# A change to a kernel

A Trainium2 kernel in raw Bass. Each change is traced through the code before it is run; then its result is given, and at the end why.

## The inputs

From the reference program:

~~~python
D_MODEL = 1024
BATCH = 1
SEQ = 256
DEPTH = 2
D_FF = 2816
N_NORMS = 6
EPS = 1e-6
HEAD_DIM = 64
CONV_CH = 512
CONV_K = 31
SWA_HQ = 8
SWA_HKV = 2
SWA_G = SWA_HQ // SWA_HKV
WINDOW = 128
BLK = 128
FOX_H = 16
AB_IN = 2 * CONV_CH + SWA_HQ * HEAD_DIM + 2 * SWA_HKV * HEAD_DIM
AB_OUT = CONV_CH + SWA_HQ * HEAD_DIM
FOX_IN = 3 * FOX_H * HEAD_DIM + FOX_H
FOX_OUT = FOX_H * HEAD_DIM
NEG = -1e30
CHUNK = 64
N_A_LAYERS = DEPTH // 2
N_B_LAYERS = DEPTH - N_A_LAYERS
A_HEADS = 8
A_DQK = D_MODEL // 16
A_DV = D_MODEL // 8
A_QK = A_HEADS * A_DQK
A_V = A_HEADS * A_DV
A_IN = 2 * A_QK + 2 * A_V + 2 * A_HEADS
B_HEADS = 16
B_DH = D_MODEL // B_HEADS
B_DIM = B_HEADS * B_DH
LEFT_CHUNKS = 8
BAND = (LEFT_CHUNKS + 1) * CHUNK
MAX_REL = 256
N_REL = 2 * MAX_REL + 1
D_FF_2 = -(-8 * D_MODEL // (3 * 256)) * 256
NEG_INIT = -1e30
_drawn_inputs = setup_inputs
def setup_inputs(seed=0):
    out = dict(first_inputs(seed))
    for name, value in second_inputs(seed + 1).items():
        if name != "x":
            out[name + "_2"] = value
    return out
def setup_inputs(seed=0):
    import zlib
    import numpy as np
    out = dict(_drawn_inputs(seed))
    spreads = {}
    factors = {'a_g_head_2': 4.106, 'b_rel_bias_2': 8.0, 'kv_norm_g_2': 5.711}
    for name, (base, spread) in spreads.items():
        noise = np.random.default_rng([zlib.crc32(name.encode()), seed]).standard_normal(out[name].shape)
        drawn = base * np.exp(spread * noise) if base else spread * noise
        out[name] = __import__('jax').numpy.asarray(drawn.astype(out[name].dtype))
    for name, factor in factors.items():
        out[name] = (out[name] * factor).astype(out[name].dtype)
    return out
~~~

## The kernel

This version passes the check below. Parts that the changes do not touch are left out, as marked.

~~~python
import itertools
from contextlib import ExitStack
import concourse.bass as bass
from concourse import mybir
F32 = mybir.dt.float32
F32R = mybir.dt.float32r
BF16 = mybir.dt.bfloat16
ALU = mybir.AluOpType
ACT = mybir.ActivationFunctionType
AX_X = mybir.AxisListType.X
P = 128
S = 256
T = S // P
# ... lines 14 to 20 left out
CH = 512
CB = CH // P
TAPS = 31
EPS = 1e-6
NEG = -1e30
DH = 64
# ... lines 27 to 30 left out
SWA, FOX, MLSTM, REL = range(4)
HEADS = {SWA: 8, FOX: 16, MLSTM: 8, REL: 16}
PAIRS = {m: n // 2 for m, n in HEADS.items()}
PAIR0 = {SWA: 0, FOX: 4, MLSTM: 12, REL: 16}
AUG0 = {FOX: 0, MLSTM: 8}
AHEAD = {SWA: 2, FOX: 2, MLSTM: 1, REL: 2}
EARLY = {FOX: "q1", MLSTM: "v1", REL: "q1"}
SEGMENTS = ((0, 0, 0), (P, 1, 0), (2 * P, 1, 1))
O_PAIR0 = {SWA: 0, FOX: 4, REL: 12}
O_BLOCK = {SWA: 4, FOX: 0, REL: 0}
# ... lines 41 to 49 stand in the diff
        nonlocal piece
        steps.append(dict(kind=kind, piece=piece, n=n_pieces, **more))
        piece += n_pieces
    def ffn(index, pre_g, post_g, block):
        add("pre", g=pre_g)
        add("ffn", 2 * NC + NC, index=index, block=block)
# ... lines 56 to 58 left out
        for form, what, n in chunks:
# ... lines 60 to 98 left out
    turns = 0
# ... lines 100 to 123 left out
def program(nc, A, out):
# ... lines 125 to 127 left out
    with ExitStack() as ctx:
        def sb(name, shape, dt=F32):
            return ctx.enter_context(nc.sbuf_tensor(name, shape, dt))
        def sem(name):
            return ctx.enter_context(nc.semaphore(name))
# ... lines 133 to 147 left out
        epst = sb("epst", [P, 1])
# ... lines 149 to 157 left out
        ident = sb("ident", [P, P])
        ones = sb("ones", [P, P])
        upper = sb("upper", [P, P])
        mean_w = sb("mean_w", [P, P])
# ... lines 162 to 171 left out
        qs = sb("qs", [P, 8, S])
        kt = sb("kt", [P, 8, S])
        dist = kt[:, 0:2, :].rearrange("p a b -> p (a b)")[:, 0:3 * P]
# ... lines 175 to 185 stand in the diff
        zw = sb("zw", [P, KB, 32])
        by_32 = sb("by_32", [P, 32])
# ... lines 188 to 203 left out
        prob = [shared[:, i * 6 * P:(i + 1) * 6 * P].rearrange("p (e n) -> p e n", e=2) for i in range(3)]
# ... lines 205 to 210 left out
        rmass = sb("rmass", [P, 48, T])
        hs_ms = sb("hs_ms", [P, T, 8])
        hs_r = sb("hs_r", [P, T, 8])
        ps = ctx.enter_context(nc.psum_tensor("ps", [P, 8, 512], F32))
        y_bank = lambda t: ps[:, 2 * t:2 * t + 2, :]
        GU_BANKS = {0: (4, 6), 1: (5, 7)}
        GU_LAST, GU_LOOP = (4, 5), 4
# ... lines 218 to 225 left out
        small_landed = sem("small_landed")
# ... lines 227 to 230 left out
        consts_made = sem("consts_made")
# ... lines 232 to 260 left out
        by_32_made = sem("by_32_made")
        lf_step = sem("lf_step")
# ... lines 263 to 268 stand in the diff
        squared = sem("squared")
        var_made = sem("var_made")
        conv_rstd = sem("conv_rstd")
# ... lines 272 to 275 left out
        qk_made = sem("qk_made")
        rel_masked = sem("rel_masked")
# ... lines 278 to 284 stand in the diff
        o_hi_made = sem("o_hi_made")
        o_lo_made = sem("o_lo_made")
# ... lines 287 to 305 left out
        def proj_source(s):
            m, what = s["mixer"], s["what"]
            if what in ("kv", "z"):
                return IN_W[m], IN_COL[m, what]
            part, at = what[0], int(what[1])
# ... lines 311 to 338 left out
        def _(sp):
            def piece(p, pairs, more=0):
# ... lines 341 to 343 left out
                for dst, src in pairs(raw[slot]):
                    sp.dma_start(dst, src).then_inc(raw_landed[slot], 16)
# ... lines 346 to 412 left out
        def _(pool):
            def spread(v, n=P):
                return v.partition_broadcast(n)
            def gate_columns(m):
                pool.dma_start(zw[:, :, 0:16], rows(IN_W[m], 0, KB, IN_COL[m, "z"], 16)).then_inc(zw_landed, 16)
                bias = A["fox_b_f"][0] if m == FOX else A["a_b_gate_2"][0]
                pool.dma_start(z_bias[:, :], spread(bias)).then_inc(zw_landed, 16)
            n_const = 0
            def const(ins):
                nonlocal n_const
                n_const += 1
                ins.then_inc(consts_made, 1)
            def select(m, pattern, base, mult, fill, op=ALU.not_equal):
                pool.wait_ge(consts_made, n_const)
# ... lines 427 to 432 left out
            def gain_load(u):
                s = gained[u]
                if u >= 2:
                    last = gained[u - 2]
                    if last["kind"] == "post":
                        pool.wait_ge(normed_y, 4 * (last["at_normed"] + 1))
                    else:
                        pool.wait_ge(xn_made, 4 * (last["at"] + 1))
# ... lines 441 to 457 left out
            for h in range(8):
                pool.wait_ge(consts_made, n_const)
                const(nc.gpsimd.tensor_scalar(alibi_b[:, h, :], dist[:, :], -2.0 ** -(h + 1), None, ALU.mult))
            select(alibi_b[:, :, 0:P], [[0, 8], [-1, P]], 0, 1, NEG, ALU.is_ge)
            select(alibi_b[:, :, P:3 * P], [[0, 8], [-1, S]], P, 1, NEG, ALU.is_ge)
            select(alibi_b[:, :, P:3 * P], [[0, 8], [1, S]], -1, -1, NEG, ALU.is_ge)
# ... lines 464 to 469 stand in the diff
            gain_load(1)
            pool.dma_start(conv_rows[0:TAPS, :], A["conv_w"][0]).then_inc(small_landed, 16)
# ... lines 472 to 477 stand in the diff
                    ahead = gained[u + 2]
                    if ahead.get("loads") == MLSTM:
                        pool.wait_ge(gates_made, GATES[FOX] + 1)
                        pool.wait_ge(lf_made, 1)
                        gate_columns(MLSTM)
                        pool.wait_ge(x_added, 4 * ahead["post"]["at"])
                        pool.dma_start(og_gain, spread(A["a_g_head_2"][0])).then_inc(og_landed, 16)
                    if ahead.get("loads") == REL:
                        pool.wait_ge(hs_made, T * HEADS[MLSTM])
                        table = A["b_rel_bias_2"]
                        pool.dma_start(mx[:, :, :], bass.AP(table.tensor, table.offset + MAX_REL_1 - (P - 1),
                                                            [[1, P], [N_REL, 16], [1, S]])).then_inc(rel_landed, 16)
# ... lines 490 to 495 stand in the diff
            def link(ins):
                nonlocal n_step
                n_step += 1
                ins.then_inc(act_step, 1)
            def linked():
                if n_step:
                    act.wait_ge(act_step, n_step)
            def hi(p, more=0, more_landed=0):
# ... lines 504 to 507 left out
                nc.scalar.copy(w_hi[slot][:, :], raw[slot][:, :]).then_inc(hi_made, 1)
            hi_upto, hi_skip = next_splits(hi)
            def root(src, ln, dst, eps_tile, made):
# ... lines 511 to 513 left out
                nc.scalar.activation(dst, ln, ACT.Exp, scale=-0.5).then_inc(made, 1)
# ... lines 515 to 529 left out
            def pre_square(s, t):
                if s["post"]:
                    act.wait_ge(x_added, 4 * s["post"]["at"] + 2 * t + 2)
# ... lines 533 to 538 left out
            def turn(s, *groups):
                for g in groups:
# ... lines 541 to 544 left out
                    nc.scalar.copy(xt_hi[:, 4 * half:4 * half + 4, t * P:(t + 1) * P],
                                   ps[:, bank, :].rearrange("p (k n) -> p k n", k=4)).then_inc(xt_hi_made, 1)
# ... lines 547 to 625 left out
            def proj(s):
                m, form, what, b0 = s["mixer"], s["form"], s["what"], half_of(s)
                last = s["piece"] + s["n"] - 1
                if what == "a0":
                    act.wait_ge(conv_turned, 1)
# ... lines 631 to 647 left out
                if s["n"]:
                    act.wait_ge(piece_used, last + 1)
                if form == "feature":
                    blocks = ps[:, b0:b0 + 4, 0:S]
                    if what[0] == "a":
                        at = 2 * int(what[1])
                        nc.scalar.copy(a_in[:, at:at + 2, :], ps[:, b0:b0 + 2, 0:S])
                        done = nc.scalar.activation(a_gate[:, at:at + 2, :], ps[:, b0 + 2:b0 + 4, 0:S],
                                                    ACT.Sigmoid)
                    elif what[0] == "k":
                        at = 4 * int(what[1])
                        done = nc.scalar.copy(kt[:, at:at + 4, :], blocks)
                    elif m == SWA:
                        for odd in range(2):
                            r = slice(64 * odd, 64 * odd + 64)
                            for kv in range(2):
                                done = nc.scalar.mul(qs[64 * kv:64 * kv + 64, odd:4:2, :],
                                                     ps[r, b0 + 2 * kv:b0 + 2 * kv + 2, 0:S], DH ** -0.5)
                    else:
                        at = 4 * int(what[1])
                        done = nc.scalar.mul(qs[:, at:at + 4, :], blocks, DH ** -0.5)
                elif form == "token":
                    at = 512 * int(what[1])
                    if what[0] == "v":
                        done = nc.scalar.copy(vt[:, :, at:at + 512], ps[:, b0:b0 + 2, :])
                    else:
# ... lines 674 to 680 stand in the diff
                    nc.scalar.copy(z_rows, ps[:, b0, 0:S]).then_inc(z_rows_made, 1)
                    act.wait_ge(gates_made, GATES[m] + 2)
                    done = nc.scalar.copy(z[:, :, :], ps[:, b0 + 1, 0:32].rearrange("p (t c) -> p t c", t=T))
                elif form == "sums":
                    act.wait_ge(gates_made, GATES[m] + 3)
                    done = nc.scalar.copy(c_rows[:, :], ps[:, b0, 0:S])
                done.then_inc(proj_read, 1)
# ... lines 688 to 697 left out
            def probs(m, u):
# ... lines 699 to 705 left out
                if m == SWA:
                    for e in range(2):
                        nc.scalar.activation(em[:, h + e, :], ntop[:, h + e, :], ACT.Exp,
                                             bias=sinks[:, u + 4 * e:u + 4 * e + 1])
                for e in range(2):
                    for q in range(T):
                        cols = slice(P * q, P * q + P * (q + 1))
                        sums = {} if m == MLSTM else dict(accum_out=mass[:, h + e, q:q + 1])
                        src = prob[u % 3][:, e, cols] if m == REL else ps[:, bank0 + e, cols]
# ... lines 715 to 728 stand in the diff
            def values_hi(m, u):
                act.wait_ge(o_made, PAIR0[m] + u + 1)
                nc.scalar.copy(xt_hi[:, O_BLOCK[m] + u, :], ps[:, 6 + u % 2, 0:S]).then_inc(o_hi_made, 1)
            def mix(s):
                m = s["mixer"]
                U, p = PAIRS[m], s["piece"]
                if m == SWA:
# ... lines 736 to 747 stand in the diff
                if m == MLSTM:
                    turn(s, 0, 1)
# ... lines 750 to 757 left out
                if m in (FOX, REL):
                    hi_upto(p + RING)
# ... lines 760 to 773 stand in the diff
                        for b in (2 * g, 2 * g + 1):
                            link(nc.scalar.activation(a_sq[:, b, :], a_in[:, b, :], ACT.Silu,
                                                      bias=conv_cols[:, b, TAPS + 2:TAPS + 3],
                                                      scale=conv_cols[:, b, TAPS + 1:TAPS + 2]))
                        linked()
                        nc.scalar.copy(xt_hi[:, two, :], a_sq[:, two, :]).then_inc(conv_hi, 1)
                    nc.scalar.preload_act_table_set(TABLES)
            def pair_squares(u):
# ... lines 782 to 795 left out
                if u % 2:
                    act.wait_ge(hs_sq, u + 1)
                    four = slice(2 * u - 2, 2 * u + 2)
                    link(nc.scalar.activation(hs_ms[:, :, four], hs_ms[:, :, four], ACT.Ln, bias=epst[:, 0:1],
                                              scale=1.0 / P))
# ... lines 801 to 805 left out
            act.dma_start(x[:, 0, :], A["x"][0, 0:P, :]).then_inc(x_landed[0], 16)
            nc.scalar.preload_act_table_set(TABLES)
            act.wait_ge(consts_made, 4)
# ... lines 809 to 824 left out
        def _(dve):
            n_step = 0
            def link(ins):
                nonlocal n_step
                n_step += 1
                ins.then_inc(dve_step, 1)
            def linked():
                if n_step:
                    dve.wait_ge(dve_step, n_step)
# ... lines 834 to 931 left out
            def ffn(s):
                f, p = s["index"], s["piece"]
                def hidden_lo(src, odd):
                    nc.vector.tensor_tensor(ht_lo[odd][:, :, :], src, ht_hi[odd][:, :, :].bitcast(F32),
                                            ALU.subtract).then_inc(ht_lo_made, 1)
                r_wide = r_row[:, :].rearrange("p (k n) -> p k n", k=1).to_broadcast([P, 2, S])
                def chunk_(c, odd, more=0, pieces=True, banks=None):
# ... lines 939 to 947 left out
                    else:
                        summed = 2 * (NC - 3) * f + 2 * (c - 2)
                        dve.wait_ge(gu_copied, (NC - 3) * f + c - 1)
                        for n, dst in enumerate((sg, hid)):
                            if n == 1:
                                dve.wait_ge(ht_lo_made, NC * f + c)
                            two = slice(GU_LOOP + 2 * n, GU_LOOP + 2 * n + 2)
                            nc.vector.tensor_tensor(dst[:, :, :], ps[:, two, 0:S], gu_part[:, 2 * n:2 * n + 2, :],
                                                    ALU.add).then_inc(gu_summed, 1)
# ... lines 957 to 964 left out
                    nc.vector.tensor_tensor(hid[:, :, :], hid[:, :, :], sg[:, :, :], ALU.mult).then_inc(hid_made, 1)
# ... lines 966 to 971 left out
                for t in range(T):
                    dve.wait_ge(silu_made, (NC + 1) * f + t + 1)
                    nc.vector.scalar_tensor_tensor(out=hid[:, t, :], in0=ps[:, GU_BANKS[0][t], FC:2 * FC],
                                                   scalar=rstd[:, t:t + 1], in1=sg[:, t, :],
                                                   op0=ALU.mult, op1=ALU.mult).then_inc(hid_made, 1)
# ... lines 977 to 988 left out
                    chunk_(c + 1, 1, 3 * c)
                chunk_(NC - 1, 0, pieces=False, banks=GU_LAST)
# ... lines 991 to 1005 stand in the diff
                        ins.then_inc(conv_made, 1)
            def proj(s):
                m, form, what = s["mixer"], s["form"], s["what"]
                last = s["piece"] + s["n"] - 1
                after = steps[steps.index(s) + 1]
                if after["kind"] == "again":
                    lo_upto(last + RING - 2)
                    turn(after, 0, 1)
                    lo_upto(last + RING - 1)
                    turn(after, 2, 3)
                if what == EARLY.get(m):
                    lo_upto(last)
# ... lines 1018 to 1037 stand in the diff
                    dve.wait_ge(zw_landed, 32 * (1 + (m == MLSTM)))
                    for t in range(T):
                        ins = nc.vector.tensor_tensor(z[:, t, :], z[:, t, :], z_bias[:, :], ALU.add)
                    ins.then_inc(lf_step, 1)
                    dve.wait_ge(lf_step, base + 1)
                    nc.vector.scalar_tensor_tensor(out=z_neg[:, :, :], in0=z[:, :, :], scalar=-1.0, in1=z[:, :, :],
                                                   op0=ALU.mult, op1=ALU.min).then_inc(lf_step, 1)
# ... lines 1045 to 1065 left out
                    for sign in range(2):
                        for part in range(1, 3):
                            at = 24 * sign + 8 * part
# ... lines 1069 to 1102 left out
            def pair_bias(u):
                nc.vector.tensor_scalar(aug_h[u % 2][:, :], aug_q[:, :], head_rows[:, u:u + 1], None,
                                        ALU.mult).then_inc(aug_made, 1)
            def tops(m, u):
# ... lines 1107 to 1109 left out
                if m == REL:
# ... lines 1111 to 1114 left out
                    for e in range(2):
                        for q in range(T):
                            cols = slice(P * q, P * q + P * (q + 1))
                            bias = mx[:, 2 * u + e, P - 1::-1] if q == 0 else mx[:, 2 * u + e, ::-1]
# ... lines 1119 to 1135 left out
            def values_lo(m, u):
                dve.wait_ge(o_hi_made, O_PAIR0[m] + u + 1)
                kb = O_BLOCK[m] + u
                nc.vector.tensor_tensor(xt_lo[:, kb, :], ps[:, 6 + u % 2, 0:S], xt_hi[:, kb, :].bitcast(F32),
                                        ALU.subtract).then_inc(o_lo_made, 1)
            def hs(u):
                n = PAIR0[MLSTM] + u
                dve.wait_ge(o_made, n + 1)
                for e in range(2):
                    j = 2 * u + e
                    for t in range(T):
                        nc.vector.scalar_tensor_tensor(
                            out=xn[:, t, j * P:(j + 1) * P], in0=ps[:, 6 + u % 2, e * S + t * P:e * S + (t + 1) * P],
                            scalar=rmass[:, 2 * n + e, t:t + 1], in1=o_gate[:, t, j * P:(j + 1) * P],
                            op0=ALU.mult, op1=ALU.mult).then_inc(hs_made, 1)
            def mix(s):
                m = s["mixer"]
                U, p = PAIRS[m], s["piece"]
# ... lines 1154 to 1177 stand in the diff
                    gated(1)
                    lo_upto(p + RING - 1)
# ... lines 1180 to 1189 left out
            def gated(half):
                dve.wait_ge(hs_made, T * 4 * (half + 1))
                dve.wait_ge(hs_rstd, half + 1)
                for t in range(T):
                    by_head = half_cols(xn, t, half).rearrange("p (h n) -> p h n", h=4)
                    r = hs_r[:, t, 4 * half:4 * half + 4].unsqueeze(2).to_broadcast([P, 4, P])
                    nc.vector.tensor_tensor(by_head, by_head, r, ALU.mult).then_inc(hs_gated, 1)
            def normalise(m, u):
                n, h = PAIR0[m] + u, 2 * (PAIR0[m] + u)
                two = slice(h, h + 2)
                dve.wait_ge(prob_made, n + 1)
                pr = prob[u % 3]
                if m == MLSTM:
                    dve.wait_ge(qk_made, u + 1)
                    for e in range(2):
                        for q in range(T):
                            cols = slice(P * q, P * q + P * (q + 1))
                            ins = nc.vector.scalar_tensor_tensor(out=pr[:, e, cols], in0=ps[:, 2 + e, cols],
                                                                 scalar=1.0, in1=pr[:, e, cols], op0=ALU.mult,
                                                                 op1=ALU.mult, accum_out=mass[:, h + e, q:q + 1])
                    ins.then_inc(prob_normed, 1)
                    dve.wait_ge(prob_normed, n + 1)
                    link(nc.vector.scalar_tensor_tensor(out=mass2[:, two, :], in0=mass[:, two, :], scalar=-1.0,
                                                        in1=mass[:, two, :], op0=ALU.mult, op1=ALU.max))
                    linked()
                    link(nc.vector.tensor_tensor(top[:, two, :], mass2[:, two, :], em[:, two, :], ALU.max))
                    linked()
                    link(nc.vector.reciprocal(rmass[:, two, :], top[:, two, :]))
                    linked()
                    return
                total = mass
                if m == SWA:
# ... lines 1222 to 1252 stand in the diff
                                            ALU.subtract).then_inc(conv_lo, 1)
            def row_masks():
                dve.wait_ge(consts_made, 2)
                half = ident[:, :].rearrange("p (e r) -> p e r", e=2)[:, :, 0:48]
                link(nc.vector.reduce_sum(head_pick[:, :, :], half.rearrange("p e (x c) -> p e c x", c=8), AX_X))
                link(nc.vector.reduce_sum(part_pick[:, :, :], half.rearrange("p e (x c) -> p e x c", c=8), AX_X))
# ... lines 1259 to 1264 left out
                linked()
                nc.vector.reduce_sum(by_32[:, :], ident[:, :].rearrange("p (g c) -> p c g", g=4), AX_X)\
                    .then_inc(by_32_made, 1)
            row_masks()
            for s in steps:
                k = s["kind"]
# ... lines 1271 to 1277 stand in the diff
                elif k == "again":
                    lo_upto(s["piece"] + RING - 1)
# ... lines 1280 to 1288 left out
        def _(pe):
# ... lines 1290 to 1308 left out
            def turn(s, *groups):
                for g in groups:
                    t, half, bank = group_place(s, g)
                    if s["kind"] == "mix":
                        pe.wait_ge(hs_gated, g + 1)
                    else:
                        pe.wait_ge(xn_made, 4 * s["at"] + g + 1)
# ... lines 1316 to 1356 left out
            def ffn(s):
# ... lines 1358 to 1409 left out
                if f == 0:
                    pe.wait_ge(consts_made, N_ONES)
# ... lines 1412 to 1433 left out
            def z_by_token(m, b0):
                pe.wait_ge(by_32_made, 1)
# ... lines 1436 to 1440 left out
            def proj(s):
                m, form, what, b0, p = s["mixer"], s["form"], s["what"], half_of(s), s["piece"]
                if s["chunk"] >= 2:
                    pe.wait_ge(proj_read, s["chunk"] - 1)
                if what == "v0":
                    first_product(s, (b0, b0 + 1), False)
                    return
                n = steps.index(s)
# ... lines 1449 to 1461 stand in the diff
                    for n, (first, xs) in enumerate(itertools.product((0, 4), (xt_hi, xt_lo))):
                        for g in range(4):
                            ins = nc.tensor.matmul(ps[32 * g:32 * g + 32, b0, 0:S], zw[:, first + g, :],
                                                   xs[:, first + g, :].bitcast(F32), start=n == 0, stop=n == 3)
                    ins.then_inc(gates_made, 1)
                elif form == "sums":
                    pe.wait_ge(lf_made, 1 + (m == MLSTM))
                    last = m != MLSTM
# ... lines 1470 to 1489 left out
                else:
                    for half in range(2):
# ... lines 1492 to 1496 left out
                        for two, k in ((two, k) for two in ((0, 2) if by_two else (0,)) for k in range(4)):
# ... lines 1498 to 1501 left out
                            cols = slice(512 * k, 512 * (k + 1))
# ... lines 1503 to 1508 left out
                            else:
                                ins = threes([(ps[:, b0 + b, 0:S], xt_hi[:, kb, :], xt_lo[:, kb, :],
                                               wh[:, b * P:(b + 1) * P], wl[:, b * P:(b + 1) * P], *ends)
                                              for b in range(two, two + 2 if by_two else 4)], stands="w")
# ... lines 1513 to 1516 left out
                        if half == 0 and what == EARLY.get(m):
# ... lines 1518 to 1523 stand in the diff
                if u >= AHEAD[m]:
                    if m == REL:
# ... lines 1526 to 1545 left out
                if m == MLSTM:
                    products(aug_h[u % 2], aug_k, 0, False, True).then_inc(scores_made, 1)
                    if u >= 1:
                        pe.wait_ge(prob_normed, n)
                    products(qs[:, u, :], kt[:, kb, :], 2, True, True).then_inc(qk_made, 1)
# ... lines 1551 to 1555 left out
            def turn_probs(s, u):
# ... lines 1557 to 1562 left out
                pe.wait_ge(prob_normed, n + 1)
# ... lines 1564 to 1568 left out
            def values(m, u):
                pe.wait_ge(prob_t_made, PAIR0[m] + u + 1)
                seg = lambda e, g: prob_t[u % 2][:, e, g * P:(g + 1) * P]
                mm = nc.tensor.matmul
                if m == MLSTM:
                    if u >= 2:
                        pe.wait_ge(hs_sq, u - 1)
                    for e in range(2):
                        v = lambda key: vt[:, key, (2 * u + e) * P:(2 * u + e + 1) * P]
                        o = ps[:, 6 + u % 2, e * S:(e + 1) * S]
                        mm(o[:, 0:P], seg(e, 0), v(0), start=True, stop=True)
                        mm(o[:, P:S], seg(e, 1), v(0), start=True, stop=False)
                        ins = mm(o[:, P:S], seg(e, 2), v(1), start=False, stop=True)
                else:
                    if u >= 2:
                        pe.wait_ge(o_lo_made, O_PAIR0[m] + u - 1)
# ... lines 1585 to 1592 stand in the diff
                U = PAIRS[m]
                if m == SWA:
# ... lines 1595 to 1600 stand in the diff
                    if m in (FOX, REL) and k == U - 1:
# ... lines 1602 to 1610 stand in the diff
                    values(m, U - 1)
                    pe.wait_ge(xt_lo_made, 4 * s["turn"] + 2)
                    out_piece(s["out"], 0)
                    turn(s, 2, 3)
                    out_piece(s["out"], 1)
                elif m == SWA:
                    values(m, U - 1)
                else:
                    pe.wait_ge(prob_made, PAIR0[m] + U)
                    out_piece(s["out"], 0, [1])
                    values(m, U - 1)
                    out_piece(s["out"], 1)
# ... lines 1623 to 1638 stand in the diff
                for t in tiles:
                    ins = half_product(ps[:, 2 * t + n, :], q, half, t, (4 * half, None))
                if t == T - 1:
                    ins.then_inc(piece_used, 1)
            def out_(s):
# ... lines 1644 to 1651 left out
                pre = steps[steps.index(s) + 2]
# ... lines 1653 to 1665 left out
            pe.wait_ge(consts_made, 2)
            for s in steps:
# ... lines 1668 to 1677 left out
                elif k == "mix":
                    pe.wait_ge(consts_made, N_CONST)
# ... lines 1680 to 1702 left out
~~~

## The check

Each version is built for the chip and then run in the instruction-level simulator with its race detector on. The run must end, and the outputs must be finite and agree with the reference within bounds. A version can fail by a data race, a semaphore race, a deadlock, NaN or inf, wrong values, a read of memory that it has not written, or a refusal by the build. The simulator fills memory that was never written with NaN and refuses most reads of bytes that still belong to an earlier tile.

## Change 1, to the kernel above

~~~diff
--- before.py
+++ after.py
@@ -41,9 +41,11 @@
 GATES = {FOX: 0, MLSTM: 3}
 LF_STEPS = 4
 MAX_REL_1 = 256
-N_CONST = 29
+N_CONST = 30
 N_ONES = 5
-TAPS_AT = (5, 2, 5, 5, 5, 5)
+PHASES = 4
+TURNS = 8
+PE_CB = 2
 def plan():
     steps, piece = [], 0
     def add(kind, n_pieces=0, **more):
@@ -175,11 +177,16 @@
         vt = sb("vt", [P, T, D])
         mx = sb("mx", [P, 16, S])
         a_in = mx[:, 0:4, :]
-        a_gate = mx[:, 4:8, :]
-        acc = mx[:, 8:12, :]
-        a_sq = mx[:, 12:16, :]
-        a_pad = sb("a_pad", [P, CB, TAPS - 1 + S])
-        conv_rows = sb("conv_rows", [TAPS + 3, CH])
+        acc = mx[:, 4:8, :]
+        a_sq = mx[:, 8:12, :]
+        a_gate = mx[:, 12:16, :]
+        a_pad = sb("a_pad", [P, CB - PE_CB, TAPS - 1 + S])
+        a_phases = mx[:, 6:15, :].rearrange("p a b -> p (a b)")[:, 0:PE_CB * 4 * (TAPS - 1 + S)]\
+            .rearrange("p (b c n) -> p b c n", b=PE_CB, c=4)
+        conv_stand = vt[:, :, :].rearrange("p t n -> p (t n)").rearrange("p (g n) -> p g n", n=32)
+        conv_phases = qs[0:TURNS, 0:4, :].rearrange("p a b -> p (a b)")
+        v_swa = qs[:, 4, :].rearrange("p (t n) -> p t n", t=T)
+        conv_rows = kt[0:TAPS + 3, 4:6, :].rearrange("p a b -> p (a b)")
         conv_cols = sb("conv_cols", [P, CB, TAPS + 3])
         o_gate = mx[:, 0:8, :].rearrange("p a b -> p (a b)").rearrange("p (t n) -> p t n", t=T)
         og_gain = kt[:, 4:8, :].rearrange("p a b -> p (a b)")
@@ -263,6 +270,10 @@
         conv_turned = sem("conv_turned")
         a_made = sem("a_made")
         conv_ready = sem("conv_ready")
+        conv_stands = sem("conv_stands")
+        phases_padded = sem("phases_padded")
+        conv_spread = sem("conv_spread")
+        conv_summed = sem("conv_summed")
         conv_made = sem("conv_made")
         mean_made = sem("mean_made")
         centered = sem("centered")
@@ -278,7 +289,6 @@
         top_made = sem("top_made")
         prob_made = sem("prob_made")
         prob_normed = sem("prob_normed")
-        rmass_made = sem("rmass_made")
         prob_turned = sem("prob_turned")
         prob_t_made = sem("prob_t_made")
         o_made = sem("o_made")
@@ -464,6 +474,7 @@
             const(nc.gpsimd.memset(lf[:, :, :], 0.0))
             const(nc.gpsimd.memset(ig[:, :, :], 0.0))
             const(nc.gpsimd.memset(a_pad[:, :, :], 0.0))
+            const(nc.gpsimd.memset(conv_phases, 0.0))
             const(nc.gpsimd.memset(zw[:, :, 16:32], 0.0))
             assert n_const == N_CONST, n_const
             pool.wait_ge(raw_landed[1], 32)
@@ -472,6 +483,13 @@
             for n, name in enumerate(("conv_b", "conv_ln_g", "conv_ln_b")):
                 pool.dma_start(conv_rows[TAPS + n:TAPS + n + 1, :], A[name]).then_inc(small_landed, 16)
             pool.dma_start(sinks[:, :], spread(A["swa_sinks"][0])).then_inc(small_landed, 16)
+            pool.wait_ge(consts_made, N_CONST)
+            late = A["conv_w"][0][:, (CB - PE_CB) * P:CH]
+            for n in range(PHASES):
+                turns = len(range(n, TAPS, PHASES))
+                by_group = conv_phases[0:turns, :].rearrange("q (g s c) -> q g s c", s=PHASES, c=32)
+                pool.dma_start(by_group[:, :, n, :], late[n:TAPS:PHASES, :].rearrange("q (g c) -> q g c", c=32))\
+                    .then_inc(small_landed, 16)
             gate_columns(FOX)
             for u, s in enumerate(gained):
                 if u + 2 < len(gained):
@@ -490,6 +508,16 @@
                         pool.wait_ge(rel_landed, 16)
                         nc.gpsimd.memset(mx[0:64, :, 0:64], NEG).then_inc(rel_masked, 1)
                     gain_load(u + 2)
+                    if s["kind"] == "pre" and s["whole"]:
+                        pool.wait_ge(a_made, 2)
+                        for pad in (slice(0, TAPS - 1), slice(S + TAPS - PHASES, S + TAPS - 1)):
+                            nc.gpsimd.memset(a_phases[:, :, :, pad], 0.0).then_inc(phases_padded, 1)
+                        pool.wait_ge(phases_padded, 2)
+                        for c in range(4):
+                            for n in range(PHASES):
+                                at = TAPS - 1 - n
+                                pool.dma_start(a_phases[32 * n:32 * n + 32, :, c, at:at + S],
+                                               a_in[32 * c:32 * c + 32, CB - PE_CB:CB, :]).then_inc(conv_spread, 16)
         @block.scalar
         def _(act):
             n_step = 0
@@ -674,7 +702,7 @@
                         done = nc.scalar.activation(o_gate[:, :, at:at + 512], ps[:, b0:b0 + 2, :], ACT.Sigmoid)
                 elif form == "both":
                     nc.scalar.copy(kt[:, 0, :], ps[:, b0, 0:S])
-                    done = nc.scalar.copy(vt[:, :, 0:P], ps[:, b0 + 2:b0 + 4, 0:P])
+                    done = nc.scalar.copy(v_swa, ps[:, b0 + 2:b0 + 4, 0:P])
                 elif form == "gates":
                     act.wait_ge(gates_made, GATES[m] + 1)
                     linked()
@@ -715,14 +743,6 @@
                         done = nc.scalar.activation(prob[u % 3][:, e, cols], src, ACT.Exp,
                                                     bias=ntop[:, h + e, q:q + 1], **sums)
                 done.then_inc(prob_made, 1)
-            def swa_normalise(u):
-                act.wait_ge(rmass_made, u + 1)
-                for e in range(2):
-                    for q in range(T):
-                        cols = slice(P * q, P * q + P * (q + 1))
-                        pr = prob[u % 3][:, e, cols]
-                        done = nc.scalar.activation(pr, pr, ACT.Copy, scale=rmass[:, 2 * u + e, q:q + 1])
-                done.then_inc(prob_normed, 1)
             def turned_probs(m, u):
                 act.wait_ge(prob_turned, PAIR0[m] + u + 1)
                 nc.scalar.copy(prob_t[u % 2][:, :, :], ps[:, 4:6, 0:3 * P]).then_inc(prob_t_made, 1)
@@ -736,12 +756,22 @@
                     for u in range(AHEAD[m]):
                         probs(m, u)
                 for k in range(U):
-                    if m == SWA:
-                        swa_normalise(k)
                     if m != MLSTM and k >= 2:
                         values_hi(m, k - 2)
                     if AHEAD[m] <= k + 1 < U:
                         probs(m, k + 1)
+                    if m == SWA and k == 1:
+                        for g in range(2):
+                            act.wait_ge(centered, g + 1)
+                            nc.scalar.activation(a_sq[:, 2 * g:2 * g + 2, :], a_in[:, 2 * g:2 * g + 2, :], ACT.Square)\
+                                .then_inc(squared, 1)
+                    if m == SWA and k == 3:
+                        act.wait_ge(var_made, 1)
+                        link(nc.scalar.activation(a_gate[:, 0, :].rearrange("p (t n) -> p t n", t=T),
+                                                  ps[:, 4:6, 3 * P:4 * P], ACT.Ln, bias=epst[:, 0:1]))
+                        linked()
+                        nc.scalar.activation(a_gate[:, 1, :], a_gate[:, 0, :], ACT.Exp, scale=-0.5)\
+                            .then_inc(conv_rstd, 1)
                     turned_probs(m, k)
                     if m == MLSTM and k >= 1:
                         pair_squares(k - 1)
@@ -760,14 +790,6 @@
                 if m == SWA:
                     hi_upto(s["piece"] + RING)
                     twos = [slice(2 * g, 2 * g + 2) for g in range(2)]
-                    for g, two in enumerate(twos):
-                        act.wait_ge(centered, g + 1)
-                        nc.scalar.activation(a_sq[:, two, :], a_in[:, two, :], ACT.Square).then_inc(squared, 1)
-                    act.wait_ge(var_made, 1)
-                    link(nc.scalar.activation(a_gate[:, 0, :], ps[:, 5, 0:S], ACT.Ln, bias=epst[:, 0:1]))
-                    linked()
-                    nc.scalar.activation(a_gate[:, 1, :], a_gate[:, 0, :], ACT.Exp, scale=-0.5)\
-                        .then_inc(conv_rstd, 1)
                     nc.scalar.preload_act_table_set(SILU_TABLES)
                     for g, two in enumerate(twos):
                         act.wait_ge(conv_normed, g + 1)
@@ -991,15 +1013,14 @@
                 end = p + 3 * NC
                 lo_skip(end)
                 lo_upto(end)
-            def taps(group, first, last):
-                n0, b0 = 2 * TAPS * group, 2 * group
+            def taps(first, last):
                 for j in range(first, last):
-                    for b in range(b0, b0 + 2):
+                    for b in range(CB - PE_CB):
                         if j == 0:
                             ins = nc.vector.tensor_scalar(acc[:, b, :], a_pad[:, b, 0:S], conv_cols[:, b, 0:1],
                                                           conv_cols[:, b, TAPS:TAPS + 1], ALU.mult, ALU.add)
                         else:
-                            dve.wait_ge(conv_made, n0 + 2 * j + (b - b0) - 1)
+                            dve.wait_ge(conv_made, 2 * j + b - 1)
                             ins = nc.vector.scalar_tensor_tensor(
                                 out=acc[:, b, :], in0=a_pad[:, b, j:j + S], scalar=conv_cols[:, b, j:j + 1],
                                 in1=acc[:, b, :], op0=ALU.mult, op1=ALU.add)
@@ -1018,20 +1039,23 @@
                     for u in range(AHEAD[m]):
                         tops(m, u)
                 lo_upto(last + RING - (after["kind"] != "proj"))
+                if what == "a0":
+                    dve.wait_ge(consts_made, N_CONST)
+                    dve.wait_ge(by_32_made, 1)
+                    dve.wait_ge(conv_turned, 1)
+                    n = 4 * PE_CB * TURNS
+                    nc.vector.tensor_tensor(conv_stand, ps[:, 7, S:S + n].unsqueeze(2).to_broadcast([P, n, 32]),
+                                            by_32[:, :].unsqueeze(1).to_broadcast([P, n, 32]), ALU.mult)\
+                        .then_inc(conv_stands, 1)
                 if what[0] == "a":
                     group = int(what[1])
                     dve.wait_ge(proj_read, s["chunk"] + 1)
                     two = slice(2 * group, 2 * group + 2)
-                    nc.vector.tensor_tensor(a_pad[:, two, TAPS - 1:], a_in[:, two, :], a_gate[:, two, :],
-                                            ALU.mult).then_inc(a_made, 1)
-                    dve.wait_ge(a_made, group + 1)
+                    gated_a = a_in[:, two, :] if group else a_pad[:, :, TAPS - 1:]
+                    nc.vector.tensor_tensor(gated_a, a_in[:, two, :], a_gate[:, two, :], ALU.mult).then_inc(a_made, 1)
+                    dve.wait_ge(a_made, 1)
                     dve.wait_ge(conv_ready, 1)
-                    if group == 0:
-                        taps(0, 0, 14)
-                    else:
-                        taps(0, 14, TAPS)
-                if what == "kv":
-                    taps(1, 0, TAPS_AT[0])
+                    taps(*((0, 14), (14, TAPS))[group])
                 if form == "gates":
                     base = LF_STEPS * (m == MLSTM)
                     dve.wait_ge(proj_read, s["chunk"] + 1)
@@ -1154,24 +1178,29 @@
                 if m == SWA:
                     for u in range(AHEAD[m]):
                         tops(m, u)
-                    taps(1, TAPS_AT[0], sum(TAPS_AT[:2]))
                 for k in range(U):
                     if m == MLSTM:
                         normalise(m, k)
                     if AHEAD[m] <= k + 1 < U:
                         tops(m, k + 1)
-                    if m == SWA:
-                        normalise(m, k)
                     if m != MLSTM and k >= 2:
                         values_lo(m, k - 2)
-                    if m in (FOX, REL):
+                    if m in (SWA, FOX, REL):
                         normalise(m, k)
                     if m == MLSTM and k == 3:
                         gated(0)
                     if m == MLSTM and k >= 1:
                         hs(k - 1)
-                    if m == SWA:
-                        taps(1, sum(TAPS_AT[:k + 2]), sum(TAPS_AT[:k + 3]))
+                    if m == SWA and k == 0:
+                        dve.wait_ge(conv_summed, 1)
+                        for b in range(PE_CB):
+                            at = CB - PE_CB + b
+                            nc.vector.tensor_scalar(acc[:, at, :], ps[:, 6, b * S:(b + 1) * S],
+                                                    conv_cols[:, at, TAPS:TAPS + 1], None, ALU.add).then_inc(conv_made, 1)
+                    if m == SWA and k == 1:
+                        conv_center()
+                    if m == SWA and k == 3:
+                        conv_scale()
                 if m == MLSTM:
                     turn(s, 0, 1)
                     hs(U - 1)
@@ -1222,31 +1251,28 @@
                     link(nc.vector.tensor_tensor(mass2[:, two, :], mass[:, two, :], em[:, two, :], ALU.add))
                     linked()
                     total = mass2
-                ins = nc.vector.reciprocal(rmass[:, two, :], total[:, two, :])
-                if m == SWA:
-                    ins.then_inc(rmass_made, 1)
-                    return
-                link(ins)
+                link(nc.vector.reciprocal(rmass[:, two, :], total[:, two, :]))
                 linked()
                 for q in range(T):
                     cols = slice(P * q, P * q + P * (q + 1))
                     ins = nc.vector.tensor_tensor(pr[:, :, cols], pr[:, :, cols],
                                                   rmass[:, two, q:q + 1].to_broadcast([P, 2, P * (q + 1)]), ALU.mult)
                 ins.then_inc(prob_normed, 1)
-            def conv_end():
-                taps(1, sum(TAPS_AT), TAPS)
+            twos = [slice(2 * g, 2 * g + 2) for g in range(2)]
+            def conv_center():
                 dve.wait_ge(mean_made, 1)
-                twos = [slice(2 * g, 2 * g + 2) for g in range(2)]
+                mean = ps[:, 4:6, 3 * P:4 * P].unsqueeze(1).to_broadcast([P, 2, T, P])
                 for two in twos:
-                    nc.vector.tensor_tensor(a_in[:, two, :], acc[:, two, :],
-                                            ps[:, 4:5, 0:S].to_broadcast([P, 2, S]), ALU.subtract)\
-                        .then_inc(centered, 1)
+                    by_tile = [v[:, two, :].rearrange("p b (t n) -> p b t n", t=T) for v in (a_in, acc)]
+                    nc.vector.tensor_tensor(by_tile[0], by_tile[1], mean, ALU.subtract).then_inc(centered, 1)
+            def conv_scale():
                 dve.wait_ge(conv_rstd, 1)
                 for g, two in enumerate(twos):
                     dve.wait_ge(centered, g + 1)
                     nc.vector.tensor_tensor(a_in[:, two, :], a_in[:, two, :],
                                             a_gate[:, 1:2, :].to_broadcast([P, 2, S]), ALU.mult)\
                         .then_inc(conv_normed, 1)
+            def conv_end():
                 for g, two in enumerate(twos):
                     dve.wait_ge(conv_hi, g + 1)
                     nc.vector.tensor_tensor(xt_lo[:, two, :], a_sq[:, two, :], xt_hi[:, two, :].bitcast(F32),
@@ -1271,7 +1297,7 @@
                 if k in ("pre", "final"):
                     if k == "pre" and s["stat"] == 1:
                         dve.wait_ge(consts_made, N_CONST)
-                        dve.wait_ge(small_landed, 16 * 5)
+                        dve.wait_ge(small_landed, 16 * 9)
                         nc.vector.tensor_scalar(neg_sinks[:, :, :], sinks[:, :].rearrange("p (e u) -> p u e", e=2),
                                                 -1.0, None, ALU.mult)
                     norms(s)
@@ -1449,13 +1475,18 @@
                 after, twice = steps[n + 1], steps[n - 1]["kind"] == "again"
                 pe.wait_ge(xt_lo_made, 4 * (s["after_turn"] + 1) - 2 * twice)
                 if what == "a0":
-                    pe.wait_ge(small_landed, 16 * 5)
+                    pe.wait_ge(small_landed, 16 * 9)
                     for b in range(CB):
                         ins = nc.tensor.transpose(ps[:, 7, b * (TAPS + 3):(b + 1) * (TAPS + 3)],
                                                   conv_rows[:, b * P:(b + 1) * P], ident[0:TAPS + 3, 0:TAPS + 3])
+                    for g in range(4 * PE_CB):
+                        ins = nc.tensor.matmul(ps[:, 7, S + TURNS * g:S + TURNS * g + TURNS],
+                                               conv_phases[:, P * g:P * (g + 1)], ident[0:TURNS, 0:TURNS],
+                                               start=True, stop=True)
                     ins.then_inc(conv_turned, 1)
                 if what == "a1":
                     pe.wait_ge(conv_ready, 1)
+                    pe.wait_ge(conv_stands, 1)
                 if form == "gates":
                     pe.wait_ge(consts_made, N_CONST)
                     pe.wait_ge(zw_landed, 32 * (1 + (m == MLSTM)))
@@ -1518,6 +1549,16 @@
                             pe.wait_ge(proj_read, s["chunk"])
                             for u in range(AHEAD[m]):
                                 scores(m, u)
+            def conv_late():
+                pe.wait_ge(conv_spread, 16 * 4 * PHASES)
+                for b in range(PE_CB):
+                    for q in range(TURNS):
+                        for c in range(4):
+                            g, at = 4 * b + c, PHASES * q
+                            ins = nc.tensor.matmul(ps[32 * c:32 * c + 32, 6, b * S:(b + 1) * S],
+                                                   conv_stand[:, TURNS * g + q, :], a_phases[:, b, c, at:at + S],
+                                                   start=q == 0, stop=q == TURNS - 1)
+                ins.then_inc(conv_summed, 1)
             def scores(m, u):
                 n, kb = PAIR0[m] + u, 0 if m == SWA else u
                 bank0 = 0 if m == MLSTM else 2 * (u % 2)
@@ -1585,8 +1626,9 @@
                     for c, qt, key in SEGMENTS:
                         for e in range(2):
                             c0 = (e if m == SWA else 2 * u + e) * DH
+                            v = v_swa if m == SWA else vt
                             ins = mm(ps[64 * e:64 * e + 64, 6 + u % 2, qt * P:(qt + 1) * P],
-                                     vt[:, key, c0:c0 + DH], seg(e, c // P), start=key == 0, stop=key == qt)
+                                     v[:, key, c0:c0 + DH], seg(e, c // P), start=key == 0, stop=key == qt)
                 ins.then_inc(o_made, 1)
             def mix(s):
                 m = s["mixer"]
@@ -1595,6 +1637,7 @@
                     pe.wait_ge(proj_read, chunks_before(s))
                     for u in range(AHEAD[m]):
                         scores(m, u)
+                    conv_late()
                 for k in range(U):
                     if k + AHEAD[m] < U:
                         scores(m, k + AHEAD[m])
@@ -1602,9 +1645,15 @@
                         pe.wait_ge(prob_made, PAIR0[m] + U - 1)
                         pe.wait_ge(o_lo_made, O_PAIR0[m] + 4)
                         out_piece(s["out"], 0, [0])
+                    if m == SWA and k == 1:
+                        pe.wait_ge(conv_made, 2 * TAPS + PE_CB)
+                        over_channels(acc).then_inc(mean_made, 1)
                     turn_probs(s, k)
                     if k >= 1:
                         values(m, k - 1)
+                    if m == SWA and k == 2:
+                        pe.wait_ge(squared, 2)
+                        over_channels(a_sq).then_inc(var_made, 1)
                 if m == MLSTM:
                     pe.wait_ge(prob_made, PAIR0[m] + U)
                     turn(s, 0, 1)
@@ -1623,16 +1672,13 @@
                 if m == SWA:
                     pe.wait_ge(o_lo_made, O_PAIR0[m] + PAIRS[m])
                     out_piece(s["out"], 0)
-                    for t, (made, bank, src) in enumerate(((mean_made, 4, acc), (var_made, 5, a_sq))):
-                        for b in range(CB):
-                            if t == 0:
-                                pe.wait_ge(conv_made, 2 * TAPS * (b // 2 + 1))
-                            else:
-                                pe.wait_ge(squared, b // 2 + 1)
-                            ins = nc.tensor.matmul(ps[:, bank, 0:S], mean_w[:, :], src[:, b, :], start=b == 0,
-                                                   stop=b == CB - 1)
-                        ins.then_inc(made, 1)
-                        out_piece(s["out"], 1, [t])
+                    out_piece(s["out"], 1)
+            def over_channels(src):
+                for t in range(T):
+                    for b in range(CB):
+                        ins = nc.tensor.matmul(ps[:, 4 + t, 3 * P:4 * P], mean_w[:, :], src[:, b, t * P:(t + 1) * P],
+                                               start=b == 0, stop=b == CB - 1)
+                return ins
             def out_piece(s, n, tiles=range(T)):
                 q, half = s["piece"] + n, out_half(s, n)
                 split(q)
~~~

### Trace

1. Hunks in diff order.
- Constants: N_CONST 30, PHASES 4, TURNS 8, PE_CB 2; TAPS_AT is gone.
- Buffers: `acc` is mx 4:8, `a_sq` 8:12, `a_gate` 12:16. `a_phases` takes 2288 elements from mx 6. `conv_stand` lies on vt, `conv_phases` on qs 0:4, `v_swa` on qs 4, `conv_rows` on kt 4:6. `a_pad` is halved.
- Semaphores: four added, `rmass_made` removed.
- Pool: one memset, four weight DMAs, two pad memsets, sixteen spread DMAs.
- ACT: `v_swa` copy; SWA normalise removed; Square at k=1, Ln/Exp at k=3.
- DVE: taps only for blocks 0 and 1; `conv_stand` product; bias add at k=0, `conv_center` at k=1, `conv_scale` at k=3; SWA now normalises on DVE.
- PE: eight small matmuls into bank 7, `conv_late` into bank 6, `over_channels` into columns 384:512 of banks 4 and 5.

2. Are the counts right? One more `const` gives 29+1=30. `small_landed` gets 1+3+1+4=9 DMAs, and both waits ask for 16*9. `conv_spread` gets 16 DMAs of 16, which is 256, and `16 * 4 * PHASES` is 256. `conv_made` reaches 62 from taps and 64 after the two adds; PE asks for `2 * TAPS + PE_CB` = 64. In `taps`, j=1,b=0 waits for 1, j=1,b=1 for 2, and j=30,b=1 for 60: each is the preceding write of that block. The counts agree.

3. Is the phase arithmetic right? `late[n:TAPS:PHASES]` has 8, 8, 8 and 7 rows, as `turns` has. Row q, phase n holds tap 4q+n. The identity matmul gives w at partition 32n+c, column q. `by_32` makes each 32-wide group diagonal. `a_phases` at partition 32n+i, column x, holds a[x-30+n]; the read at 4q+s gives a[s+(4q+n)-30], the causal tap. The absent tap 31 has weight zero from the `conv_phases` memset. Its last column is 28+255=283, inside 286.

4. Is any column of `a_phases` unwritten? Phase 0 fills 30..285 and pads 0..29. Phase 3 fills 27..282 and pads 283..285. `pool.wait_ge(phases_padded, 2)` orders the memsets before the DMAs that overlap them. Every byte is finite.

5. Does the alias on mx destroy live data? `a_phases` covers acc 2:4, a_sq 0:4 and most of a_gate 0:3. Pool starts after `a_made` 2, so both gate products are finished. Taps touch only mx 4 and 5. Blocks 2 and 3 of acc are written after `dve.wait_ge(conv_summed, 1)`. a_sq waits for `centered`, and a_gate for `var_made`, both downstream. Whether exactly one pre step is `whole` is left out.

6. The qs, kt and vt aliases: a0 reads `conv_phases` and `conv_rows` before `conv_turned`, and ACT waits for that in a0. SWA q writes blocks 0..3, v uses block 4, k uses kt 0; none overlap. vt has 2048 elements, equal to 64 groups of 32. Earlier FFN aliases and the chunk order are left out.

7. Does `conv_late` damage its own sums? b is outermost, so b=0 closes all eight turns in each quadrant before b=1 starts. The Trainium skill's PSUM page says a start flag clears bits, not data, over bank × written quadrants, so b=0's finished sums survive. `values(0)` writes bank 6 only after PE has passed conv_made 64, hence after DVE read it.

8. Does the moved order lock? PE k=1 waits for 64, which DVE produces at k=0 after `conv_summed`. PE then issues the mean, and `turn_probs(1)` needs DVE normalise(1), which stands before `conv_center`. ACT k=1 issues probs(2), then Square after `centered`, then turned_probs(1). At k=2 PE needs prob_t_made 2 and squared 2, both from ACT k=1. At k=3 ACT waits for var_made from PE k=2, and DVE waits for conv_rstd. No cycle shows in the printed waits.

9. Did removing ACT's normalise lose an order? `prob_normed` now comes from DVE, after its wait on prob_made n+1. probs(3) reuses slot 0 at ACT k=2, after ACT's own turned_probs(0) waited for prob_turned 1. The ring is safe.

10. Operands: the centring views have three free dimensions, one input in PSUM; the stand product has one PSUM and one SBUF input. The new matmuls stand at partitions 0/32/64/96 with full K, and the others use eight rows. Pool touches only SBUF. These are legal.

11. Who touches bank 7 after `conv_turned`? DVE reads columns 256:320 for `conv_stand` after `dve.wait_ge(conv_turned, 1)`. ACT waits for the same semaphore in a0; its next lines are left out, but `conv_cols` comes from the transposes in that bank. No printed wait orders the two readers. The PE waits on conv_ready and conv_stands protect only a1's writes.

12. Who touches banks 4 and 5? At k=2 PE issues turn_probs(2), then values(1), which waits for prob_t_made 2, then `pe.wait_ge(squared, 2)` and `over_channels(a_sq)`. ACT's turned_probs(2) reads `ps[:, 4:6, 0:3 * P]` and signals prob_t_made 3. Neither PE wait covers that read: both signals come from ACT at k=1. So PE writes 384:512 while ACT may read 0:384 of the same banks and quadrants.

13. Does another line close it? The same shape occurs at k=1: `over_channels(acc)` waits only for conv_made 64, while turned_probs(0) may be reading. After mean_made, DVE's `conv_center` reads 384:512 while PE proceeds to turn_probs(1), whose printed wait prob_normed 2 comes before `conv_center` on DVE. Bytes are disjoint throughout, so values survive a byte-level model. The skill's PSUM page, however, counts any two engines on one bank × quadrant as a collision even at disjoint columns, and asks for guards by bank. The removed code put mean and var in banks 4 and 5 after values(3), where prob_t_made 4 had closed ACT's read.

14. Weighing: arithmetic, counts, aliases and semaphore graph hold. Bank sharing is the only fault found: bank 7 (ACT and DVE) comes first, though ACT's line is unseen; banks 4 and 5 at k=1 and k=2 rest on printed lines. If conflicts are judged by bank, the version is forecast to fail as a race. If only bytes are compared, it should pass, so confidence is moderate.

Verdict before the run: it fails with a data race (chance of passing: 48 in 100).

### Result

The version failed with a data race.

~~~text
PsumBankConflict: PSUM bank conflict (core 0): Activation READ(ps) and the earlier PE WRITE(ps) both use PSUM bank 4, partitions 0-31, and nothing orders them: the earlier instruction is PE instruction #1531 and engine Activation is only synchronized with PE instructions through #1520.
Prior Instruction I-5518 :  PE Matmult out=[dt.float32@ps_set+2432:[[4096, 128], [1, 128]]] in=[dt.float32@mx_set+1536:[[4096, 128], [1, 128]], dt.float32@mean_w_set:[[128, 128], [1, 128]]] start_tensor_calc=False stop_tensor_calc=False tile_size=(128, 128) tile_position=(0, 0) 
Current Instruction I-1023 : ACT TensorCopy wait:S[prob_turned]>=1 out=[dt.float32@shared_set+2304:[[3840, 128], [1, 768]]] in=[dt.float32@ps_set+2048:[[4096, 128], [512, 2], [1, 384]]]  update:S[prob_t_made]++1
~~~

## Trying a fix

Step 13 found it: address 2432 is bank 4, column 384, where `over_channels(acc)` at k=1 meets `turned_probs(0)`, held at `prob_turned` 1. Missing are waits on `prob_t_made` before both sums, and on `centered` and `conv_rstd` before the next transposes. Bank 7's readers may need `conv_ready`, likely ACT's signal.

~~~diff
--- before.py
+++ after.py
@@ -1044,4 +1044,5 @@
                     dve.wait_ge(by_32_made, 1)
                     dve.wait_ge(conv_turned, 1)
+                    dve.wait_ge(conv_ready, 1)
                     n = 4 * PE_CB * TURNS
                     nc.vector.tensor_tensor(conv_stand, ps[:, 7, S:S + n].unsqueeze(2).to_broadcast([P, n, 32]),
@@ -1648,5 +1649,9 @@
                     if m == SWA and k == 1:
                         pe.wait_ge(conv_made, 2 * TAPS + PE_CB)
+                        pe.wait_ge(prob_t_made, PAIR0[m] + k)
                         over_channels(acc).then_inc(mean_made, 1)
+                        pe.wait_ge(centered, 2)
+                    if m == SWA and k == 3:
+                        pe.wait_ge(conv_rstd, 1)
                     turn_probs(s, k)
                     if k >= 1:
@@ -1654,4 +1659,5 @@
                     if m == SWA and k == 2:
                         pe.wait_ge(squared, 2)
+                        pe.wait_ge(prob_t_made, PAIR0[m] + k + 1)
                         over_channels(a_sq).then_inc(var_made, 1)
                 if m == MLSTM:
~~~

Each PE write to banks 4 and 5 now follows the last ACT or DVE read there. The new risk is a deadlock. DVE reaches `conv_center` using only scores issued by k=0, `turned_probs(2)` needs only the transposes already issued, and `conv_rstd` follows `var_made`, so no cycle shows. The early `conv_ready` wait rests on left-out ACT lines, though DVE already waited for it in a0. A later fault could still have been hidden. Chance of passing: 84 in 100.

The patched version passed the check.

The run confirms the patch under this check, not on a chip, where it was not run. It cures the fault and keeps the moved work; the centring no longer overlaps `turn_probs(1)`, nor the third copy the variance matmuls. "`turned_probs(2)` needs only the transposes already issued" is too narrow: ACT first passes `values_hi` and `probs(3)`. That `conv_ready` comes from ACT was a guess at left-out lines. No hunk ran alone, so bank 7's wait is unproven.

## Why change 1 failed

Two engines' accesses to one PSUM bank and quadrant need an order even where the columns differ. The Trainium skill's PSUM page measured a TensorE write against a ScalarE read there as an error even at disjoint columns, so a chip is exposed when they overlap (not run). Before the change both sums followed `values(m, U - 1)`, whose `prob_t_made` wait had closed ACT's last copy, and no SWA transposes came after them.

The trace in hindsight. The forecast of a data race was right. Step 13 decided it with the k=1 pair and the wait that does not cover it.

Step 14 is false in "bank 7 (ACT and DVE) comes first": the report is bank 4, ACT against PE. Step 11's doubt rests on left-out ACT lines. The failing run did not report those two readers, and the patched version orders them if ACT gives `conv_ready`, so its pass does not show whether they needed it.

Step 12's k=2 pair is the same fault one trip later. Step 13's `conv_center` against `turn_probs(1)` was likewise real by the printed waits, though `turn_probs` has left-out lines. The patched version orders both, but the failing run named neither.

To carry over. When a result is moved into spare columns of a PSUM bank that another engine drains, check that the write is ordered after that drain, directly or through other waits, and that the next write is ordered after the result's reader, by bank and quadrant, not by column.
